# Wide hi/lo products over the paired activation halves for the attention and retention query/key groups, with both PSUM accumulators taken by one group and the task prologues adapted

A Trainium2 kernel in Tile, reviewed for correctness before it was run.

## The reference

~~~python
import jax, jax.numpy as jnp
from jax import lax
import numpy as np
D_MODEL = 2048
BATCH = 1
SEQ = 256
DEPTH = 1
RET_HEADS = 4
RET_HEAD_DIM = 256
RET_WIDTH = RET_HEADS * RET_HEAD_DIM
RET_CHUNK = 128
RET_ROPE_THETA = 10000.0
MOBA_HEADS = 8
MOBA_HEAD_DIM = 128
MOBA_WIDTH = MOBA_HEADS * MOBA_HEAD_DIM
MOBA_BLOCK = 256
MOBA_TOPK = 3
MOBA_Q_CHUNK = 64
ROPE_THETA = 500000.0
ROT_DIM = MOBA_HEAD_DIM // 4
D_FF = 5632
CONV_WIDTH = 3
EPS = 1e-6
IN_SIZES = (RET_WIDTH, RET_WIDTH, RET_WIDTH, RET_WIDTH,
            MOBA_WIDTH, MOBA_WIDTH, MOBA_WIDTH,
            D_MODEL, D_MODEL)
IN_TOTAL = sum(IN_SIZES)
kernel_name = "hybrid_retention_moba_convffn"
def rmsnorm(x, w):
    xf = x.astype(jnp.float32)
    y = xf * lax.rsqrt(jnp.mean(xf * xf, axis=-1, keepdims=True) + EPS)
    return (y * w.astype(jnp.float32)).astype(x.dtype)
def rotary(x, rot_dim, theta):
    S = x.shape[1]
    pos = jnp.arange(S, dtype=jnp.float32)
    inv_freq = jnp.asarray(theta, jnp.float32) ** (-jnp.arange(0, rot_dim, 2, dtype=jnp.float32) / rot_dim)
    ang = pos[:, None] * inv_freq[None, :]
    cos = jnp.cos(ang)[None, :, None, :]
    sin = jnp.sin(ang)[None, :, None, :]
    xr = x[..., :rot_dim].astype(jnp.float32)
    x1, x2 = jnp.split(xr, 2, axis=-1)
    rot = jnp.concatenate([x1 * cos - x2 * sin, x2 * cos + x1 * sin], axis=-1).astype(x.dtype)
    return jnp.concatenate([rot, x[..., rot_dim:]], axis=-1)
def retention(q, k, v):
    B, S, H, dk = q.shape
    dv = v.shape[-1]
    C = RET_CHUNK
    N = S // C
    q = q.astype(jnp.float32)
    k = k.astype(jnp.float32) * (dk ** -0.5)
    v = v.astype(jnp.float32)
    log_g = jnp.log1p(-jnp.exp2(-5.0 - jnp.arange(H, dtype=jnp.float32)))
    i = jnp.arange(C, dtype=jnp.float32)
    diff = i[:, None] - i[None, :]
    causal = diff >= 0
    decay = jnp.where(causal[None], jnp.exp(log_g[:, None, None] * jnp.where(causal, diff, 0.0)[None]), 0.0)
    xi = jnp.exp(log_g[:, None] * (i[None, :] + 1.0))
    zeta = jnp.exp(log_g[:, None] * (C - 1.0 - i[None, :]))
    g_chunk = jnp.exp(log_g * C)
    def to_chunks(t):
        return t.reshape(B, N, C, H, t.shape[-1]).transpose(1, 0, 3, 2, 4)
    def step(state, xs):
        qc, kc, vc = xs
        scores = jnp.einsum('bhqd,bhkd->bhqk', qc, kc) * decay[None]
        inner = jnp.einsum('bhqk,bhkd->bhqd', scores, vc)
        cross = jnp.einsum('bhqd,bhde->bhqe', qc, state) * xi[None, :, :, None]
        new_state = state * g_chunk[None, :, None, None] + jnp.einsum(
            'bhkd,bhke->bhde', kc * zeta[None, :, :, None], vc)
        return new_state, inner + cross
    init = jnp.zeros((B, H, dk, dv), jnp.float32)
    _, out = lax.scan(step, init, (to_chunks(q), to_chunks(k), to_chunks(v)))
    return out.transpose(1, 0, 3, 2, 4).reshape(B, S, H, dv)
def moba_attention(q, k, v):
    B, S, H, d = q.shape
    dtype = q.dtype
    BS = MOBA_BLOCK
    Cq = MOBA_Q_CHUNK
    NB = -(-S // BS)
    S_pad = NB * BS
    NQ = S // Cq
    topk = min(MOBA_TOPK, NB)
    scale = d ** -0.5
    qh = q.transpose(0, 2, 1, 3)
    pad = ((0, 0), (0, 0), (0, S_pad - S), (0, 0))
    kb = jnp.pad(k.transpose(0, 2, 1, 3), pad).reshape(B, H, NB, BS, d)
    vb = jnp.pad(v.transpose(0, 2, 1, 3), pad).reshape(B, H, NB, BS, d)
    kmean = jnp.mean(kb.astype(jnp.float32), axis=3)
    q_all = qh.reshape(B, H, NQ, Cq, d).transpose(0, 2, 1, 3, 4).reshape(B * NQ, H, Cq, d)
    b_idx = jnp.repeat(jnp.arange(B, dtype=jnp.int32), NQ)
    n_idx = jnp.tile(jnp.arange(NQ, dtype=jnp.int32), B)
    hh = jnp.arange(H)[:, None, None]
    def step(args):
        qc, b, n = args
        kb_b, vb_b, km_b = kb[b], vb[b], kmean[b]
        q0 = n * Cq
        cb = q0 // BS
        qpos = q0 + jnp.arange(Cq)
        bscore = jnp.einsum('hqd,hnd->hqn', qc.astype(jnp.float32), km_b)
        past = jnp.arange(NB) < cb
        bscore = jnp.where(past[None, None, :], bscore, -jnp.inf)
        _, idx = lax.top_k(bscore, topk)
        valid = idx < cb
        k_sel = kb_b[hh, idx]
        v_sel = vb_b[hh, idx]
        s_sel = jnp.einsum('hqd,hqnkd->hqnk', qc, k_sel, preferred_element_type=jnp.float32) * scale
        s_sel = jnp.where(valid[..., None], s_sel, -jnp.inf).reshape(H, Cq, topk * BS)
        k_own = lax.dynamic_index_in_dim(kb_b, cb, axis=1, keepdims=False)
        v_own = lax.dynamic_index_in_dim(vb_b, cb, axis=1, keepdims=False)
        s_own = jnp.einsum('hqd,hkd->hqk', qc, k_own, preferred_element_type=jnp.float32) * scale
        kpos = cb * BS + jnp.arange(BS)
        s_own = jnp.where((kpos[None, :] <= qpos[:, None])[None], s_own, -jnp.inf)
        p = jax.nn.softmax(jnp.concatenate([s_sel, s_own], axis=-1), axis=-1).astype(dtype)
        p_sel = p[..., :topk * BS].reshape(H, Cq, topk, BS)
        p_own = p[..., topk * BS:]
        o = jnp.einsum('hqnk,hqnkd->hqd', p_sel, v_sel) + jnp.einsum('hqk,hkd->hqd', p_own, v_own)
        return o.astype(dtype)
    out = lax.map(step, (q_all, b_idx, n_idx))
    return out.reshape(B, NQ, H, Cq, d).transpose(0, 1, 3, 2, 4).reshape(B, S, H * d)
def causal_dwconv(u, w, b):
    S = u.shape[1]
    up = jnp.pad(u, ((0, 0), (CONV_WIDTH - 1, 0), (0, 0)))
    y = b
    for j in range(CONV_WIDTH):
        y = y + w[j] * up[:, j:j + S]
    return y
def setup_inputs(seed: int = 0) -> dict:
    key = jax.random.key(seed)
    ks = jax.random.split(key, 14)
    f32 = jnp.float32
    def normal(k, shape, scale):
        return jax.random.normal(k, shape, f32) * scale
    def gain(k, shape):
        return 1.0 + 0.05 * jax.random.normal(k, shape, f32)
    return {
        "x": jax.random.normal(ks[0], (BATCH, SEQ, D_MODEL), f32),
        "attn_norm_w": gain(ks[1], (DEPTH, D_MODEL)),
        "w_in": normal(ks[2], (DEPTH, D_MODEL, IN_TOTAL), D_MODEL ** -0.5),
        "ret_norm_w": gain(ks[3], (DEPTH, RET_WIDTH)),
        "w_ret_up": normal(ks[4], (DEPTH, RET_WIDTH, D_MODEL), RET_WIDTH ** -0.5),
        "w_moba_up": normal(ks[5], (DEPTH, MOBA_WIDTH, D_MODEL), MOBA_WIDTH ** -0.5),
        "w_out": normal(ks[6], (DEPTH, D_MODEL, D_MODEL), D_MODEL ** -0.5),
        "ffn_norm_w": gain(ks[7], (DEPTH, D_MODEL)),
        "w_ffn_up": normal(ks[8], (DEPTH, D_MODEL, 2 * D_FF), D_MODEL ** -0.5),
        "conv_w": normal(ks[9], (DEPTH, CONV_WIDTH, 2 * D_FF), CONV_WIDTH ** -0.5),
        "conv_b": normal(ks[10], (DEPTH, 2 * D_FF), 0.01),
        "w_ffn_down": normal(ks[11], (DEPTH, D_FF, D_MODEL), D_FF ** -0.5),
        "final_norm_w": gain(ks[12], (D_MODEL,)),
    }
def reference(x, attn_norm_w, w_in, ret_norm_w, w_ret_up, w_moba_up, w_out,
              ffn_norm_w, w_ffn_up, conv_w, conv_b, w_ffn_down, final_norm_w):
    B, S, _ = x.shape
    split_at = [int(s) for s in np.cumsum(IN_SIZES)[:-1]]
    for l in range(DEPTH):
        h = rmsnorm(x, attn_norm_w[l])
        proj = h @ w_in[l]
        rq, rk, rv, rg, mq, mk, mv, g_ret, g_moba = jnp.split(proj, split_at, axis=-1)
        rq = rotary(rq.reshape(B, S, RET_HEADS, RET_HEAD_DIM), RET_HEAD_DIM, RET_ROPE_THETA)
        rk = rotary(rk.reshape(B, S, RET_HEADS, RET_HEAD_DIM), RET_HEAD_DIM, RET_ROPE_THETA)
        rv = rv.reshape(B, S, RET_HEADS, RET_HEAD_DIM)
        o_ret = retention(rq, rk, rv)
        o_ret = o_ret * lax.rsqrt(jnp.mean(o_ret * o_ret, axis=-1, keepdims=True) + EPS)
        o_ret = o_ret.reshape(B, S, RET_WIDTH).astype(x.dtype) * ret_norm_w[l]
        o_ret = jax.nn.silu(rg) * o_ret
        mq = rotary(mq.reshape(B, S, MOBA_HEADS, MOBA_HEAD_DIM), ROT_DIM, ROPE_THETA)
        mk = rotary(mk.reshape(B, S, MOBA_HEADS, MOBA_HEAD_DIM), ROT_DIM, ROPE_THETA)
        mv = mv.reshape(B, S, MOBA_HEADS, MOBA_HEAD_DIM)
        o_moba = moba_attention(mq, mk, mv)
        merged = jax.nn.sigmoid(g_ret) * (o_ret @ w_ret_up[l]) + jax.nn.sigmoid(g_moba) * (o_moba @ w_moba_up[l])
        x = x + merged @ w_out[l]
        h2 = rmsnorm(x, ffn_norm_w[l])
        up = causal_dwconv(h2 @ w_ffn_up[l], conv_w[l], conv_b[l])
        a, b = jnp.split(up, 2, axis=-1)
        x = x + (jax.nn.silu(a) * b) @ w_ffn_down[l]
    return rmsnorm(x, final_norm_w)
_drawn_inputs = setup_inputs
def setup_inputs(seed=0):
    import zlib
    import numpy as np
    out = dict(_drawn_inputs(seed))
    spreads = {}
    factors = {'ret_norm_w': 3.491, 'conv_b': 8.0}
    for name, (base, spread) in spreads.items():
        noise = np.random.default_rng([zlib.crc32(name.encode()), seed]).standard_normal(out[name].shape)
        drawn = base * np.exp(spread * noise) if base else spread * noise
        out[name] = __import__('jax').numpy.asarray(drawn.astype(out[name].dtype))
    for name, factor in factors.items():
        out[name] = (out[name] * factor).astype(out[name].dtype)
    return out
~~~

## The kernel before

This version passed the check below.

~~~python
from contextlib import ExitStack
import numpy as np
import concourse.bass as bass
import concourse.tile as tile
from concourse import mybir
from concourse._compat import with_exitstack
F32 = mybir.dt.float32
F32R = mybir.dt.float32r
BF16 = mybir.dt.bfloat16
AF = mybir.ActivationFunctionType
OP = mybir.AluOpType
AX = mybir.AxisListType
PSUM = bass.MemoryType.PSUM
P = 128
S = 256
NT = S // P
D = 2048
KD = D // P
RH, RD = 4, 256
MH, MD = 8, 128
DFF = 5632
NFB = DFF // P
CW = 512
EPS = 1e-6
MASKED = -1e30
V_ATTN, V_RET, V_FFN, V_CONV = 0, 16, 24, 40
NVEC = V_CONV + 4 * 2 * NFB
RAW_BUFS, PART_BUFS = 4, 4
def pieces_in():
    rw, mw = RH * RD, MH * MD
    rq, rk, rv, rg = 0, rw, 2 * rw, 3 * rw
    mq = 4 * rw
    mk, mv = mq + mw, mq + 2 * mw
    gr = mq + 3 * mw
    gm = gr + D
    out = []
    for hg in range(2):
        out.append(("mv", hg, [(mv + CW * hg, CW)]))
        for hp in range(2):
            h = 4 * hg + 2 * hp
            out.append(("mqk", h, [(b + MD * x, MD) for x in (h, h + 1) for b in (mk, mq)]))
    for hg in range(2):
        out.append(("rv", hg, [(rv + CW * hg, CW)]))
        out.append(("rg", hg, [(rg + CW * hg, CW)]))
        for h in (2 * hg, 2 * hg + 1):
            out.append(("rqk", h, [(rk + RD * h, RD), (rq + RD * h, RD)]))
    gates = [(("gr", c, [(gr + CW * c, CW)]), ("gm", c, [(gm + CW * c, CW)])) for c in range(D // CW)]
    return out, gates
def plan():
    first, gates = pieces_in()
    groups = [(k, n, "w_in", cols, D) for k, n, cols in first]
    for c in range(D // CW):
        for k, n, cols in gates[c]:
            groups.append((k, n, "w_in", cols, D))
        groups.append(("um", c, "w_moba_up", [(CW * c, CW)], MH * MD))
        groups.append(("ur", c, "w_ret_up", [(CW * c, CW)], RH * RD))
    for c in range(D // CW):
        groups.append(("wo", c, "w_out", [(CW * c, CW)], D))
    for f in range(0, NFB, 2):
        cols = [(b + P * x, P) for x in (f, f + 1) for b in (0, DFF)]
        groups.append(("up", f, "w_ffn_up", cols, D))
    for c in range(D // CW):
        groups.append(("dn", c, "w_ffn_down", [(CW * c, CW)], DFF))
    return groups
@with_exitstack
def block(ctx: ExitStack, tc: tile.TileContext, a):
    nc = tc.nc
    groups = plan()
    sb = ctx.enter_context(tc.tile_pool(name="sb", bufs=1))
    wp = ctx.enter_context(tc.tile_pool(name="wp", bufs=1))
    ps = ctx.enter_context(tc.tile_pool(name="ps", bufs=1, space=PSUM))
    banks = ExitStack()
    spare = {"att": banks.enter_context(tc.tile_pool(name="psa", bufs=1, space=PSUM))}
    px = ctx.enter_context(tc.tile_pool(name="px", bufs=1))
    left, right = ExitStack(), ExitStack()
    ctx.enter_context(tc.manual_schedule())
    def pool(stack, name, side="left"):
        return stack.enter_context(tc.tile_pool(name=name, bufs=1, side=side))
    def f32(ap):
        return ap.bitcast(F32)
    raws, parts = {}, {}
    wts = a["wts"]
    n_halves = wts.shape[0]
    def spans(n):
        step = CW if n < 2 else 2 * CW
        return [slice(c, c + step) for c in range(0, 2 * CW, step)]
    def load(n, *some):
        if n < n_halves:
            if n not in raws:
                raws[n] = wp.tile([P, 2 * CW], F32, name="raw", bufs=RAW_BUFS)
            for w in some or spans(n):
                nc.sync.dma_start(raws[n][:, w], wts[n, :, w])
    def part(n, *some):
        if n < n_halves:
            if n not in parts:
                parts[n] = [wp.tile([P, 2 * CW], F32R, name=x, bufs=PART_BUFS) for x in ("whi", "wlo")]
            for w in some or spans(n):
                split2(parts[n][0][:, w], parts[n][1][:, w], raws[n][:, w])
            if not some or some[0] == spans(n)[-1]:
                raws.pop(n)
                load(n + RAW_BUFS)
    def split2(hi, lo, full, scale=None):
        if scale is None:
            nc.scalar.activation(hi, full, AF.Copy)
            nc.vector.tensor_sub(lo, full, f32(hi))
        else:
            nc.scalar.activation(hi, full, AF.Copy, scale=scale)
            nc.vector.scalar_tensor_tensor(lo, full, scale, f32(hi), op0=OP.mult, op1=OP.subtract)
    stream, between = [], []
    def mm(out, a, b, to=between, **kw):
        to.append(lambda: nc.tensor.matmul(out, a, b, **kw))
    def mm3(out, ah, al, bh, bl, start, stop, **kw):
        mm(out, ah, bh, start=start, stop=False, **kw)
        mm(out, ah, bl, start=False, stop=False, **kw)
        mm(out, al, bh, start=False, stop=stop, **kw)
    def flip(out, full):
        between.append(lambda: nc.tensor.transpose(out, full, ident))
    def issue():
        n, m = len(stream), len(between)
        first, done = n // 3, 0
        for i, one_mm in enumerate(stream):
            one_mm()
            while done < m and done * (n - first) < (i + 1 - first) * m:
                between[done]()
                done += 1
        assert done == m
        stream.clear()
        between.clear()
    def att(name):
        return spare["att"].tile([P, 512], F32, name=name, tag="att", bufs=4)
    def second_pair():
        if "up" not in spare:
            banks.close()
            spare.pop("att")
            spare["up"] = banks.enter_context(tc.tile_pool(name="psu", bufs=1, space=PSUM))
        return spare["up"].tile([P, 2, 512], F32, name="acc2", bufs=2)
    def pair(ap):
        return ap.rearrange("p (a t) -> p a t", a=2)
    def twice(ap):
        return ap[:, None, :].to_broadcast([ap.shape[0], 2, ap.shape[1]])
    def rsqrt(name, ss, n):
        nt = ss.shape[1]
        ms = sb.tile([P, nt], F32, name=name + "ms", bufs=2)
        nc.vector.tensor_scalar(ms, ss, 1.0 / n, EPS, op0=OP.mult, op1=OP.add)
        r = sb.tile([P, nt], F32, name=name, bufs=2)
        nc.gpsimd.tensor_tensor(r, ms, mhalf[:, :nt], op=OP.pow)
        return r
    def across(r):
        t = att("across")
        for j in range(NT):
            mm(t[:, j * P:(j + 1) * P], r[:, j:j + 1].to_broadcast([P, P]), ident, start=True, stop=True)
        return t[:, :S]
    tasks = []
    def spawn(task, *args, after=0):
        def stages():
            for _ in range(after):
                yield
            rest = task(*args)
            if rest is not None:
                yield from rest
        tasks.append(stages())
    def run_tasks():
        for g in list(tasks):
            try:
                next(g)
            except StopIteration:
                tasks.remove(g)
    vec = sb.tile([P, NVEC], F32, name="vec")
    nc.scalar.dma_start(vec[:, :V_RET], a["vec"][:, :V_RET])
    ident = sb.tile([P, P], F32, name="ident")
    one = sb.tile([P, 1], F32, name="one")
    nc.gpsimd.memset(one, 1.0)
    mhalf = sb.tile([P, NT], F32, name="mhalf")
    nc.gpsimd.memset(mhalf, -0.5)
    xb = px.tile([P, KD, 2, S], F32R, name="xb")
    xh, xl = xb[:, :, 0, :], xb[:, :, 1, :]
    ot = {k: px.tile([P, 8, S], F32R, name="ot" + k) for k in ("rh", "rl", "mh", "ml")}
    orows = a["out"].rearrange("(t p) d -> p t d", p=P)
    xrows = a["x"].rearrange("(t p) d -> p t d", p=P)
    p0 = pool(right, "p0", "right")
    p1 = pool(left, "p1")
    k1 = {}
    big = {}
    xts = {}
    def load_x(k):
        xts[k] = p0.tile([P, 2, S], F32, name="xt", bufs=RAW_BUFS)
        if k:
            nc.sync.dma_start(xts[k], a["xT"][:, k:k + 2, :])
            load(k // 2) if k < 2 * RAW_BUFS else None
        else:
            for j in range(2):
                nc.sync.dma_start(xts[0][:, j, :], a["xT"][:, j, :])
                load(0, spans(0)[j])
    def part_x(k):
        if k < KD:
            for j in range(2):
                split2(xh[:, k + j, :], xl[:, k + j, :], xts[k][:, j, :], vec[:, V_ATTN + k + j:V_ATTN + k + j + 1])
                if k == 0:
                    part(0, spans(0)[j])
        k -= 2
        if 0 <= k < KD:
            t = xts.pop(k)
            if k == 0:
                k1["sq"] = p0.tile([P, 2, S], F32, name="sq")
                nc.scalar.activation(k1["sq"], t, AF.Square)
            else:
                sq = p1.tile([P, 2, S], F32, name="sqk", tag="full", bufs=2)
                nc.scalar.activation(sq, t, AF.Square)
                nc.gpsimd.tensor_add(k1["sq"], k1["sq"], sq)
            if k + 2 * RAW_BUFS < KD:
                load_x(k + 2 * RAW_BUFS)
    def setup():
        yield
        cst = {}
        nc.sync.dma_start(ident, a["ident"])
        for name, p in (("mask", P), ("rcos", P), ("rsin", P), ("mcos", P), ("msin", 32)):
            cst[name] = p0.tile([p, a[name].shape[1]], F32, name=name)
            nc.sync.dma_start(cst[name], a[name])
        k1["decay"] = p1.tile([P, RH, S], F32, name="decay")
        nc.sync.dma_start(k1["decay"], a["decay"])
        nc.sync.dma_start(vec[:, V_RET:], a["vec"][:, V_RET:])
        yield
        yield
        yield
        for name, src in (("one", ident), ("mask", cst["mask"])):
            k1[name] = p1.tile([P, P], BF16, name=name + "b")
            nc.scalar.activation(k1[name], src, AF.Copy)
        ss = att("ss")
        for t in range(NT):
            for i in range(2):
                mm(ss[:, t:t + 1], k1["sq"][:, i, t * P:(t + 1) * P], one, start=i == 0, stop=i == 1)
        yield
        k1["r1"] = rsqrt("r1", ss[:, :NT], D)
        yield
        b = across(k1["r1"])
        yield
        for name, p in (("rcos", P), ("mcos", P), ("msin", 32)):
            k1[name] = p1.tile([p, S], F32, name=name + "r")
            nc.vector.tensor_mul(k1[name], cst[name], b[:p])
        k1["rsin"] = p1.tile([P, 2, S], F32, name="rsinr")
        nc.vector.scalar_tensor_tensor(k1["rsin"][:, 0, :], cst["rsin"], -1.0, b, op0=OP.mult, op1=OP.mult)
        nc.vector.tensor_mul(k1["rsin"][:, 1, :], cst["rsin"], b)
    def keep_v(acc, vh, vl):
        for t in range(NT):
            split2(vh[:, t, :], vl[:, t, :], acc[:, t, :], k1["r1"][:, t:t + 1])
    def keep_silu(acc, out):
        for t in range(NT):
            r = k1["r1"][:, t:t + 1]
            sig = p1.tile([P, CW], F32, name="sig", tag="tmp", bufs=2)
            nc.scalar.activation(sig, acc[:, t, :], AF.Sigmoid, scale=r)
            nc.vector.scalar_tensor_tensor(out[:, t, :], acc[:, t, :], r, sig, op0=OP.mult, op1=OP.mult)
    swap16 = [(i + 16) % 32 for i in range(32)]
    def moba(acc, h, vh, vl):
        hv = slice((h % 4) * MD, (h % 4 + 1) * MD)
        full = p1.tile([P, 2, S], F32, name="mfull", tag="full", bufs=2)
        nc.vector.tensor_mul(full, pair(acc), twice(k1["mcos"]))
        sw = p1.tile([32, 2, S], F32, name="sw", tag="tmp", bufs=2)
        nc.vector.stream_shuffle(sw, pair(acc[:32]), swap16)
        nc.gpsimd.tensor_mul(sw, sw, twice(k1["msin"]))
        nc.gpsimd.tensor_add(full[:32], full[:32], sw)
        yield
        kh = p1.tile([P, 2, S], F32R, name="mh", tag="kqh", bufs=4)
        kl = p1.tile([P, 2, S], F32R, name="ml", tag="kql", bufs=4)
        split2(kh, kl, full)
        yield
        s = att("s")
        mm3(s[:, :P], kh[:, 1, :P], kl[:, 1, :P], kh[:, 0, :P], kl[:, 0, :P], True, False)
        mm(s[:, :P], k1["one"], k1["mask"], start=False, stop=True)
        mm3(s[:, P:384], kh[:, 1, P:], kl[:, 1, P:], kh[:, 0, :], kl[:, 0, :], True, False)
        mm(s[:, S:384], k1["one"], k1["mask"], start=False, stop=True)
        yield
        st = p1.tile([P, 3, 2], F32, name="st", bufs=2)
        pe = p1.tile([P, 384], F32, name="pe", bufs=2)
        rows = (slice(0, P), slice(P, 384))
        for t, w in enumerate(rows):
            nc.vector.tensor_reduce(st[:, 0, t:t + 1], s[:, w], axis=AX.X, op=OP.max, negate=True)
        nc.vector.tensor_scalar_mul(st[:, 1, :], st[:, 0, :], MD ** -0.5)
        yield
        for t, w in enumerate(rows):
            nc.scalar.activation(pe[:, w], s[:, w], AF.Exp, scale=MD ** -0.5, bias=st[:, 1, t:t + 1],
                                 accum_out=st[:, 2, t:t + 1])
        ri = p1.tile([P, 2], F32, name="ri", bufs=2)
        nc.vector.reciprocal(ri, st[:, 2, :])
        for t, w in enumerate(rows):
            nc.vector.tensor_scalar_mul(pe[:, w], pe[:, w], ri[:, t:t + 1])
        yield
        pt = att("pt")
        for b in range(3):
            w = slice(b * P, (b + 1) * P)
            flip(pt[:, w], pe[:, w])
        yield
        th = p1.tile([P, 384], F32R, name="th", bufs=2)
        tl = p1.tile([P, 384], F32R, name="tl", bufs=2)
        split2(th, tl, pt[:, :384])
        yield
        o = att("o")
        mm3(o[:, :S], vh[:, 0, hv], vl[:, 0, hv], th[:, :S], tl[:, :S], True, False)
        mm3(o[:, P:S], vh[:, 1, hv], vl[:, 1, hv], th[:, S:], tl[:, S:], False, True)
        yield
        split2(ot["mh"][:, h, :], ot["ml"][:, h, :], o[:, :S])
    def retention(acc, h, vh, vl, gate):
        hv = slice((h % 2) * RD, (h % 2 + 1) * RD)
        fulls, hs, ls = [], [], []
        for x in range(2):
            full = p1.tile([P, 2, S], F32, name="rfull", tag="full", bufs=2)
            b = p1.tile([P, 2, S], F32, name="rb", tag="tmp", bufs=2)
            nc.vector.tensor_mul(full, pair(acc[:, x, :]), twice(k1["rcos"]))
            for i in range(2):
                nc.vector.tensor_mul(b[:, i, :], pair(acc[:, x, :])[:, 1 - i, :], k1["rsin"][:, i, :])
            nc.gpsimd.tensor_add(full, full, b)
            fulls.append(full)
        yield
        for full in fulls:
            hs.append(p1.tile([P, 2, S], F32R, name="rh", tag="kqh", bufs=4))
            ls.append(p1.tile([P, 2, S], F32R, name="rl", tag="kql", bufs=4))
            split2(hs[-1], ls[-1], full)
        yield
        s = att("rs")
        for i in range(2):
            mm3(s[:, :S], hs[0][:, i, :P], ls[0][:, i, :P], hs[1][:, i, :], ls[1][:, i, :], i == 0, i == 1)
        for i in range(2):
            mm3(s[:, S:384], hs[0][:, i, P:], ls[0][:, i, P:], hs[1][:, i, P:], ls[1][:, i, P:], i == 0, i == 1)
        yield
        full = p1.tile([P, 384], F32, name="sd", tag="pe", bufs=2)
        nc.vector.tensor_mul(full[:, :S], s[:, :S], k1["decay"][:, h, :])
        nc.vector.tensor_mul(full[:, S:], s[:, S:384], k1["decay"][:, h, :P])
        yield
        th = p1.tile([P, 384], F32R, name="rth", tag="th", bufs=2)
        tl = p1.tile([P, 384], F32R, name="rtl", tag="tl", bufs=2)
        split2(th, tl, full)
        yield
        o = att("ro")
        mm3(o[:, :RD], th[:, :P], tl[:, :P], vh[:, 0, hv], vl[:, 0, hv], True, True)
        mm3(o[:, RD:], th[:, P:S], tl[:, P:S], vh[:, 0, hv], vl[:, 0, hv], True, False)
        mm3(o[:, RD:], th[:, S:], tl[:, S:], vh[:, 1, hv], vl[:, 1, hv], False, True)
        yield
        ss = p1.tile([P, NT], F32, name="rss", bufs=2)
        on = p1.tile([P, NT, RD], F32, name="on", bufs=1)
        for t in range(NT):
            nc.scalar.activation(on[:, t, :], o[:, t * RD:(t + 1) * RD], AF.Square, accum_out=ss[:, t:t + 1])
        r = rsqrt("rr", ss, RD)
        yield
        for t in range(NT):
            nc.vector.scalar_tensor_tensor(on[:, t, :], o[:, t * RD:(t + 1) * RD], r[:, t:t + 1], gate[:, t, hv],
                                           op0=OP.mult, op1=OP.mult)
        yield
        tr = att("tr")
        for i in range(2):
            for t in range(NT):
                w = slice(i * P, (i + 1) * P)
                flip(tr[:, i * S + t * P:i * S + (t + 1) * P], on[:, t, w])
        yield
        for i in range(2):
            k = 2 * h + i
            split2(ot["rh"][:, k, :], ot["rl"][:, k, :], tr[:, i * S:(i + 1) * S], vec[:, V_RET + k:V_RET + k + 1])
    def flipped(full, dsth, dstl, k0, weight):
        trs = []
        for b in range(2):
            tr = att("ftr")
            for i in range(2):
                w = slice((2 * b + i) * P, (2 * b + i + 1) * P)
                for t in range(NT):
                    flip(tr[:, i * S + t * P:i * S + (t + 1) * P], full[:, t, w])
            trs.append(tr)
        yield
        for b in range(2):
            k = k0 + 2 * b
            if weight is None:
                split2(dsth[:, k:k + 2, :], dstl[:, k:k + 2, :], pair(trs[b]))
            else:
                for i in range(2):
                    split2(dsth[:, k + i, :], dstl[:, k + i, :], trs[b][:, i * S:(i + 1) * S],
                           vec[:, weight + k + i:weight + k + i + 1])
    def keep_sig(acc, out):
        for t in range(NT):
            nc.scalar.activation(out[:, t, :], acc[:, t, :], AF.Sigmoid, scale=k1["r1"][:, t:t + 1])
    def gate_moba(acc, sig):
        nc.vector.tensor_mul(sig, acc, sig)
    def merge(acc, sigr, sigm, c):
        nc.vector.tensor_mul(sigr, acc, sigr)
        nc.vector.tensor_add(sigr, sigr, sigm)
        yield
        yield from flipped(sigr, big["mh"], big["ml"], 4 * c, None)
    def residual(acc, xp, c):
        x2 = big["x2"][:, :, c * CW:(c + 1) * CW]
        nc.vector.tensor_add(x2, acc, xp)
        yield
        for t in range(NT):
            nc.scalar.activation(acc[:, t, :], x2[:, t, :], AF.Square, accum_out=big["ss2"][:, t, c:c + 1])
        yield from flipped(x2, xh, xl, 4 * c, V_FFN)
    def second_norm():
        ss = sb.tile([P, NT], F32, name="ss2t")
        nc.vector.reduce_sum(ss, big["ss2"], axis=AX.X)
        r = rsqrt("r2", ss, D)
        yield
        b = across(r)
        yield
        big["r2b"] = sb.tile([P, S], F32, name="r2b")
        nc.vector.tensor_copy(big["r2b"], b)
    def ffn_slot(f):
        if f < 8:
            return ot["rh"][:, f, :], ot["rl"][:, f, :]
        if f < 16:
            return ot["mh"][:, f - 8, :], ot["ml"][:, f - 8, :]
        return big["gh"][:, f - 16, :], big["gl"][:, f - 16, :]
    def ffn(acc, f):
        pf = big["pf"]
        u = big["u"][f % 2]
        y = pf.tile([P, 2, S], F32, name="y", bufs=2)
        if len(acc.shape) == 2:
            full = pair(acc)
        else:
            full = y
            nc.scalar.activation(y, acc[:, :, S:], AF.Copy)
            nc.vector.tensor_add(y, acc[:, :, :S], y)
        nc.vector.tensor_mul(u[:, :, 2:], full, twice(big["r2b"]))
        yield
        cv = [vec[:, V_CONV + 4 * (f + j * NFB):V_CONV + 4 * (f + j * NFB) + 4] for j in range(2)]
        for j in range(2):
            nc.scalar.activation(y[:, j, :], u[:, j, 0:S], AF.Identity, scale=cv[j][:, 0:1], bias=cv[j][:, 3:4])
        for i in (1, 2):
            for j in range(2):
                nc.vector.scalar_tensor_tensor(y[:, j, :], u[:, j, i:i + S], cv[j][:, i:i + 1], y[:, j, :],
                                               op0=OP.mult, op1=OP.add)
        yield
        g = pf.tile([P, S], F32, name="g", bufs=2)
        nc.scalar.activation(g, y[:, 0, :], AF.Silu)
        nc.vector.tensor_mul(g, g, y[:, 1, :])
        yield
        split2(*ffn_slot(f), g)
    def last(acc, c):
        w = slice(c * CW, (c + 1) * CW)
        x3 = big["x2"][:, :, w]
        nc.vector.tensor_add(x3, acc, x3)
        yield
        for t in range(NT):
            nc.scalar.activation(acc[:, t, :], x3[:, t, :], AF.Square, accum_out=big["ss3"][:, t, c:c + 1])
        nc.vector.tensor_mul(x3, x3, big["wf"][:, None, w].to_broadcast([P, NT, CW]))
    def finish(acc, t):
        c = D // CW - 1
        w = slice(c * CW, (c + 1) * CW)
        x3 = big["x2"][:, t, :]
        ss = sb.tile([P, 1], F32, name="ss3t", bufs=2)
        nc.vector.tensor_add(x3[:, w], acc, x3[:, w])
        nc.scalar.activation(acc, x3[:, w], AF.Square, accum_out=big["ss3"][:, t, c:c + 1])
        nc.vector.reduce_sum(ss, big["ss3"][:, t, :], axis=AX.X)
        r = rsqrt("r3", ss, D)
        nc.vector.tensor_mul(x3[:, w], x3[:, w], big["wf"][:, w])
        for c in range(D // CW):
            w = slice(c * CW, (c + 1) * CW)
            if c % 2:
                nc.scalar.activation(x3[:, w], x3[:, w], AF.Copy, scale=r)
                nc.scalar.dma_start(orows[:, t, w], x3[:, w])
            else:
                nc.vector.tensor_scalar_mul(x3[:, w], x3[:, w], r)
                nc.sync.dma_start(orows[:, t, w], x3[:, w])
    now = {}
    def opened(kind, n):
        if kind in ("mv", "rv"):
            now["v"] = [p1.tile([P, NT, CW], F32R, name="v" + x, bufs=2) for x in "hl"]
        elif kind == "rg":
            now["g"] = p1.tile([P, NT, CW], F32, name="gate", bufs=1)
        elif kind == "gr":
            if n == 0:
                right.close()
                big["pg"] = pool(right, "pg", "right")
            now["sr"] = big["pg"].tile([P, NT, CW], F32, name="sr", bufs=2)
        elif kind == "gm":
            now["sm"] = big["pg"].tile([P, NT, CW], F32, name="sm", bufs=1)
        elif kind == "um":
            return ot["mh"], ot["ml"]
        elif kind == "ur":
            if n == 0:
                assert len(tasks) <= 1, len(tasks)
                left.close()
                big["pm"] = pool(left, "pm")
                big["mh"], big["ml"] = (big["pm"].tile([P, KD, S], F32R, name="mg" + x) for x in "hl")
            return ot["rh"], ot["rl"]
        elif kind == "dn" and n == 0:
            big["wf"] = big["pf"].tile([P, D], F32, name="wf")
            nc.sync.dma_start(big["wf"], a["wf"][None, :].to_broadcast([P, D]))
        elif kind == "wo":
            now["xp"] = big["pm"].tile([P, NT, CW], F32, name="xp", bufs=2)
            nc.sync.dma_start(now["xp"], xrows[:, :, n * CW:(n + 1) * CW])
            return big["mh"], big["ml"]
        return xh, xl
    def closed(kind, n, acc, more):
        if kind in ("mv", "rv"):
            spawn(keep_v, acc, *now["v"], after=2 if slot == 4 else 0)
        elif kind == "rg":
            spawn(keep_silu, acc, now["g"])
        elif kind == "mqk":
            spawn(moba, acc[:, 0, :], n, *now["v"])
            spawn(moba, acc[:, 1, :], n + 1, *now["v"], after=2)
        elif kind == "rqk":
            spawn(retention, acc, n, *now["v"], now["g"])
        elif kind == "gr":
            spawn(keep_sig, acc, now["sr"])
        elif kind == "gm":
            spawn(keep_sig, acc, now["sm"])
        elif kind == "um":
            spawn(gate_moba, acc, now["sm"])
        elif kind == "ur":
            spawn(merge, acc, now["sr"], now["sm"], n)
        elif kind == "wo":
            if n == 0:
                assert not tasks, len(tasks)
                right.close()
                pr = pool(right, "pr", "right")
                big["x2"] = pr.tile([P, NT, D], F32, name="x2")
                for k in ("ss2", "ss3"):
                    big[k] = sb.tile([P, NT, 4], F32, name=k)
            spawn(residual, acc, now["xp"], n)
            if n == D // CW - 1:
                spawn(second_norm, after=1)
        elif kind == "up":
            if n == 0:
                assert not tasks, len(tasks)
                left.close()
                pf = big["pf"] = pool(left, "pf")
                big["gh"], big["gl"] = (pf.tile([P, NFB - 16, S], F32R, name="g" + x) for x in "hl")
                big["u"] = [pf.tile([P, 2, S + 2], F32, name=f"u{i}") for i in range(2)]
                for u in big["u"]:
                    nc.vector.memset(u[:, :, 0:2], 0.0)
            pairs = [acc[:, 0, :], acc[:, 1, :]] if more is None else [acc, more]
            spawn(ffn, pairs[0], n)
            spawn(ffn, pairs[1], n + 1, after=2)
        elif kind == "dn" and n < D // CW - 1:
            spawn(last, acc, n)
    idle = p1.tile([P, 2, S], F32, name="idle", tag="tmp", bufs=2)
    nc.vector.memset(idle[:, 0, :], 0.0)
    t = att("idle")
    for _ in range(5):
        nc.tensor.matmul(t[:, :S], idle[:, 0, :P], idle[:, 0, :], start=True, stop=True)
    for n in range(RAW_BUFS):
        load_x(2 * n)
    part_x(0)
    part_x(2)
    part(1)
    spawn(setup)
    def products(kind, act, accs, kc, halves, tokens, nk):
        for h, (hi, lo) in enumerate(halves):
            for j in range(2):
                kt = 4 * kc + 2 * h + j
                begin, end = kt == 0, kt == nk - 1
                xs = ffn_slot(kt) if kind == "dn" else [x[:, kt, :] for x in act]
                if len(accs) == 4:
                    for b in range(4):
                        w = slice(j * CW + b * P, j * CW + (b + 1) * P)
                        mm(accs[b], hi[:, w], xb[:, kt, :, :], start=begin, stop=False, to=stream)
                        mm(accs[b][:, :S], lo[:, w], xs[0], start=False, stop=end, to=stream)
                elif kind in ("mqk", "rqk", "up"):
                    for b in range(4):
                        w = slice(j * CW + b * P, j * CW + (b + 1) * P)
                        mm3(accs[b // 2][:, (b % 2) * S:(b % 2 + 1) * S], hi[:, w], lo[:, w], *xs,
                            begin and b % 2 == 0, end, skip_group_check=True, to=stream)
                else:
                    w = slice(j * CW, (j + 1) * CW)
                    for t in tokens:
                        tok = slice(t * P, (t + 1) * P)
                        mm3(accs[t], xs[0][:, tok], xs[1][:, tok], hi[:, w], lo[:, w], begin, end, to=stream)
    n_slots = n_halves // 2
    slot = 0
    for kind, n, _, _, rows in groups:
        nk = rows // P
        act = opened(kind, n)
        acc = ps.tile([P, 2, 512], F32, name="acc", bufs=2)
        accs = [acc[:, t, :] for t in range(NT)]
        more = None
        if kind == "up" and n >= 2:
            more = second_pair()
            accs += [more[:, t, :] for t in range(NT)]
        if (kind, n) == groups[-1][:2]:
            accs[1] = second_pair()[:, 0, :]
        for kc in range(nk // 4):
            for h in range(2):
                part_x(4 * slot + 4 + 2 * h)
                part(2 * slot + 2 + h)
            run_tasks()
            halves = [parts.pop(2 * slot + h) for h in range(2)]
            if slot < n_slots - 2:
                products(kind, act, accs, kc, halves, range(NT), nk)
                issue()
            elif slot == n_slots - 2:
                held = halves
            else:
                for t in range(NT):
                    products(kind, act, accs, kc - 1, held, [t], nk)
                    products(kind, act, accs, kc, halves, [t], nk)
                    issue()
                    finish(accs[t], t)
            slot += 1
        closed(kind, n, acc, more)
    assert not tasks and not between
    right.close()
    left.close()
    banks.close()
def stream(inputs):
    out = []
    for _, _, name, cols, rows in plan():
        w = inputs[name].reshape(rows, -1)
        w = np.concatenate([w[:, c:c + n] for c, n in cols], axis=1)
        out.append(w.reshape(rows // 256, 2, P, CW).transpose(0, 2, 1, 3).reshape(-1, P, 2 * CW))
    return np.concatenate(out, axis=0)
def constants():
    f = np.float32
    pos = np.arange(S, dtype=f)
    def angles(rot, theta):
        inv = f(theta) ** (-np.arange(0, rot, 2, dtype=f) / f(rot))
        ang = (pos[:, None] * inv[None, :]).astype(f).T
        return np.cos(ang).astype(f), np.sin(ang).astype(f)
    rcos, rsin = angles(RD, 10000.0)
    c, s = angles(MD // 4, 500000.0)
    mcos = np.concatenate([c, c, np.ones((MD - 32, S), f)])
    msin = np.concatenate([-s, s])
    lg = np.log1p(-np.exp2(f(-5) - np.arange(RH, dtype=f))).astype(f)
    diff = pos[None, :] - pos[:P, None]
    dec = np.where(diff >= 0, np.exp(lg[:, None, None] * np.maximum(diff, 0)[None]), 0).astype(f) * f(RD ** -0.5)
    decay = dec.transpose(1, 0, 2)
    i = np.arange(P)
    mask = np.where(i[None, :] <= i[:, None], f(0), f(MASKED))
    return {"rcos": rcos, "rsin": rsin, "mcos": mcos, "msin": msin, "decay": decay,
            "ident": np.eye(P, dtype=f), "mask": mask}
def kernel(**inputs):
    import concourse.bacc as bacc
    from concourse.bass_utils import run_bass_kernel_spmd
    arr = {k: np.asarray(v) for k, v in inputs.items()}
    x = arr["x"].reshape(S, D)
    def columns(v):
        return v.reshape(-1, P).T
    conv = np.concatenate([arr["conv_w"].reshape(3, -1), arr["conv_b"].reshape(1, -1)])
    conv = conv.reshape(4, 2 * NFB, P).transpose(2, 1, 0).reshape(P, -1)
    ins = {
        "wts": stream(arr),
        "x": x,
        "xT": x.T.reshape(KD, P, S).transpose(1, 0, 2),
        "vec": np.concatenate([columns(arr["attn_norm_w"]), columns(arr["ret_norm_w"]), columns(arr["ffn_norm_w"]),
                               conv], axis=1),
        "wf": arr["final_norm_w"],
        **constants(),
    }
    nc = bacc.Bacc("TRN2", target_bir_lowering=False, num_devices=1)
    arrays, aps = {}, {}
    for name, v in ins.items():
        v = np.ascontiguousarray(v)
        arrays[f"in_{name}"] = v
        aps[name] = nc.dram_tensor(f"in_{name}", v.shape, mybir.dt.from_np(v.dtype), kind="ExternalInput").ap()
    aps["out"] = nc.dram_tensor("out_0", (S, D), F32, kind="ExternalOutput").ap()
    with tile.TileContext(nc) as tc:
        block(tc, aps)
    r = run_bass_kernel_spmd(nc, [arrays], core_ids=[0])
    return r.results[0]["out_0"].reshape(1, S, D)
~~~

## The change

The `rqk` groups and every `mqk` group after the first now use the four-bank form that `up` already had. One 512-column matmul multiplies the weight's high part by both activation halves, and a 256-column matmul adds the low part, so there are two matmuls per tile instead of three. The second pair of banks comes from the existing two-buffer `acc` tag. `summed` folds the two column halves into SBUF as soon as the group closes, so that both pairs are free for the next group. Matmuls are also ordered by bank pair and by hi/lo part.

~~~diff
--- before.py
+++ after.py
@@ -249,14 +249,23 @@
             sig = p1.tile([P, CW], F32, name="sig", tag="tmp", bufs=2)
             nc.scalar.activation(sig, acc[:, t, :], AF.Sigmoid, scale=r)
             nc.vector.scalar_tensor_tensor(out[:, t, :], acc[:, t, :], r, sig, op0=OP.mult, op1=OP.mult)
     swap16 = [(i + 16) % 32 for i in range(32)]
+    def summed(acc, name):
+        full = p1.tile([P, 2, S], F32, name=name, tag="full", bufs=2)
+        nc.scalar.activation(full, acc[:, :, S:], AF.Copy)
+        nc.vector.tensor_add(full, acc[:, :, :S], full)
+        return full
     def moba(acc, h, vh, vl):
         hv = slice((h % 4) * MD, (h % 4 + 1) * MD)
-        full = p1.tile([P, 2, S], F32, name="mfull", tag="full", bufs=2)
-        nc.vector.tensor_mul(full, pair(acc), twice(k1["mcos"]))
         sw = p1.tile([32, 2, S], F32, name="sw", tag="tmp", bufs=2)
-        nc.vector.stream_shuffle(sw, pair(acc[:32]), swap16)
+        if len(acc.shape) == 2:
+            full = p1.tile([P, 2, S], F32, name="mfull", tag="full", bufs=2)
+            kq = pair(acc)
+        else:
+            full = kq = acc
+        nc.vector.stream_shuffle(sw, kq[:32], swap16)
+        nc.vector.tensor_mul(full, kq, twice(k1["mcos"]))
         nc.gpsimd.tensor_mul(sw, sw, twice(k1["msin"]))
         nc.gpsimd.tensor_add(full[:32], full[:32], sw)
         yield
         kh = p1.tile([P, 2, S], F32R, name="mh", tag="kqh", bufs=4)
@@ -297,19 +306,17 @@
         mm3(o[:, :S], vh[:, 0, hv], vl[:, 0, hv], th[:, :S], tl[:, :S], True, False)
         mm3(o[:, P:S], vh[:, 1, hv], vl[:, 1, hv], th[:, S:], tl[:, S:], False, True)
         yield
         split2(ot["mh"][:, h, :], ot["ml"][:, h, :], o[:, :S])
-    def retention(acc, h, vh, vl, gate):
+    def retention(fulls, h, vh, vl, gate):
         hv = slice((h % 2) * RD, (h % 2 + 1) * RD)
-        fulls, hs, ls = [], [], []
-        for x in range(2):
-            full = p1.tile([P, 2, S], F32, name="rfull", tag="full", bufs=2)
+        hs, ls = [], []
+        for full in fulls:
             b = p1.tile([P, 2, S], F32, name="rb", tag="tmp", bufs=2)
-            nc.vector.tensor_mul(full, pair(acc[:, x, :]), twice(k1["rcos"]))
             for i in range(2):
-                nc.vector.tensor_mul(b[:, i, :], pair(acc[:, x, :])[:, 1 - i, :], k1["rsin"][:, i, :])
+                nc.vector.tensor_mul(b[:, i, :], full[:, 1 - i, :], k1["rsin"][:, i, :])
+            nc.vector.tensor_mul(full, full, twice(k1["rcos"]))
             nc.gpsimd.tensor_add(full, full, b)
-            fulls.append(full)
         yield
         for full in fulls:
             hs.append(p1.tile([P, 2, S], F32R, name="rh", tag="kqh", bufs=4))
             ls.append(p1.tile([P, 2, S], F32R, name="rl", tag="kql", bufs=4))
@@ -489,12 +496,13 @@
             spawn(keep_v, acc, *now["v"], after=2 if slot == 4 else 0)
         elif kind == "rg":
             spawn(keep_silu, acc, now["g"])
         elif kind == "mqk":
-            spawn(moba, acc[:, 0, :], n, *now["v"])
-            spawn(moba, acc[:, 1, :], n + 1, *now["v"], after=2)
+            heads = [acc[:, 0, :], acc[:, 1, :]] if more is None else [summed(t, "mfull") for t in (acc, more)]
+            spawn(moba, heads[0], n, *now["v"])
+            spawn(moba, heads[1], n + 1, *now["v"], after=2)
         elif kind == "rqk":
-            spawn(retention, acc, n, *now["v"], now["g"])
+            spawn(retention, [summed(t, "rfull") for t in (acc, more)], n, *now["v"], now["g"])
         elif kind == "gr":
             spawn(keep_sig, acc, now["sr"])
         elif kind == "gm":
             spawn(keep_sig, acc, now["sm"])
@@ -537,20 +545,30 @@
     part_x(0)
     part_x(2)
     part(1)
     spawn(setup)
+    def wide_products(accs, k0, halves, nk, blocks):
+        tiles = [(k0 + 2 * h + j, hl, b, slice(j * CW + b * P, j * CW + (b + 1) * P))
+                 for h, hl in enumerate(halves) for j in range(2) for b in blocks]
+        for kt, (hi, _), b, w in tiles:
+            mm(accs[b], hi[:, w], xb[:, kt, :, :], start=kt == 0, stop=False, to=stream)
+        for kt, (_, lo), b, w in tiles:
+            mm(accs[b][:, :S], lo[:, w], xb[:, kt, 0, :], start=False, stop=kt == nk - 1, to=stream)
     def products(kind, act, accs, kc, halves, tokens, nk):
+        if len(accs) == 4:
+            if kind == "up":
+                for h in range(2):
+                    wide_products(accs, 4 * kc + 2 * h, halves[h:h + 1], nk, range(4))
+            else:
+                for blocks in ((0, 1), (2, 3)):
+                    wide_products(accs, 4 * kc, halves, nk, blocks)
+            return
         for h, (hi, lo) in enumerate(halves):
             for j in range(2):
                 kt = 4 * kc + 2 * h + j
                 begin, end = kt == 0, kt == nk - 1
                 xs = ffn_slot(kt) if kind == "dn" else [x[:, kt, :] for x in act]
-                if len(accs) == 4:
-                    for b in range(4):
-                        w = slice(j * CW + b * P, j * CW + (b + 1) * P)
-                        mm(accs[b], hi[:, w], xb[:, kt, :, :], start=begin, stop=False, to=stream)
-                        mm(accs[b][:, :S], lo[:, w], xs[0], start=False, stop=end, to=stream)
-                elif kind in ("mqk", "rqk", "up"):
+                if kind in ("mqk", "rqk", "up"):
                     for b in range(4):
                         w = slice(j * CW + b * P, j * CW + (b + 1) * P)
                         mm3(accs[b // 2][:, (b % 2) * S:(b % 2 + 1) * S], hi[:, w], lo[:, w], *xs,
                             begin and b % 2 == 0, end, skip_group_check=True, to=stream)
@@ -568,8 +586,11 @@
         accs = [acc[:, t, :] for t in range(NT)]
         more = None
         if kind == "up" and n >= 2:
             more = second_pair()
+        elif kind == "rqk" or kind == "mqk" and n >= 2:
+            more = ps.tile([P, 2, 512], F32, name="acc", bufs=2)
+        if more is not None:
             accs += [more[:, t, :] for t in range(NT)]
         if (kind, n) == groups[-1][:2]:
             accs[1] = second_pair()[:, 0, :]
         for kc in range(nk // 4):
~~~

## The check

The check is the build for the chip, then a run in the instruction-level simulator with its race detector on. The run must end, and the outputs must be finite and agree with the reference within bounds. The ways it can end:

A. it passes
B. a data race: two accesses to the same memory (SBUF, PSUM or DRAM) that nothing orders, a PSUM bank conflict among them
C. a semaphore race: a wait that different increments can meet, or an increment or clear that is not ordered with a wait and can change what the wait sees
D. deadlock or hang: instructions wait on each other for ever, whether the build finds the cycle, the simulator stops, or the run times out
E. NaN or inf turns up in an output or on the way
F. wrong values: finite, but they differ from the reference by more than the check allows
G. a read of memory that was never written or still holds another tile's data, or an access out of bounds
H. the build refuses the kernel: no space, an operand or instruction that the hardware rules do not allow, or a check of the builder such as low-precision accumulation
I. the chip stops the program with an error

## The review, before the run

**PSUM space.** `ps` holds `acc` with `bufs=2` at two banks each, which is four banks. `att` holds the other four. The new `more = ps.tile([P, 2, 512], F32, name="acc", bufs=2)` shares the `acc` tag, so there is no overflow. A wide group now owns both `acc` buffers, so every earlier `acc` must be released before the group's first write to `more`.

**Release of the previous accumulator, group by group** (four slots per group):
- `mv 0` is slots 0–3. Its `keep_v` has `after=2` and reads at slot 6. `mqk 0` stays narrow, so this is safe.
- `mqk 4` starts at slot 16. `mv 1`'s `keep_v` runs in `run_tasks()` of slot 16, before the products. Safe.
- `mqk 6`, `rqk 1` and `rqk 3` follow a wide group whose `summed` was emitted in `closed`. Safe.
- `rqk 0` and `rqk 2` follow `rg`, whose `keep_silu` is emitted in the first slot before the products. Safe.
- `mqk 2` is slots 8–11 and follows the **narrow** `mqk 0`. This is the doubtful place.

**`mqk 2` in detail.** `mqk 0` closes after slot 7 with `more is None`, so `heads = [acc[:, 0, :], acc[:, 1, :]]` are still PSUM views. Head 1 is spawned with `after=2`: it yields at slots 8 and 9, and its first stage reads `acc[:, 1, :]` at slot 10 (`stream_shuffle`, then `tensor_mul`).

The buffers go `mv 0`→0, `mqk 0`→1, `mqk 2` acc→0, `mqk 2` more→1. Slot 8 issues blocks (0, 1) and then blocks (2, 3). The 17th of its 32 stream matmuls is the first write of `more`. It needs `mqk 0`'s release, so it waits for VectorE work of slot 10.

VectorE must pass slot 9 first. There `part(20)` and `part(21)` write `whi`/`wlo`. With `PART_BUFS = 4`, part 20 takes part 16's buffer and part 21 takes part 17's. Parts 16 and 17 are the operands of slot 8, blocks (2, 3) included.

The cycle has three links:
- The slot 8 matmuls into `more` wait for the slot 10 VectorE read.
- That read is queued behind the slot 9 splits.
- Those splits wait for the slot 8 matmuls to finish reading parts 16 and 17.

ScalarE stops at the same slot 9 splits. The code runs under `tc.manual_schedule()`, so VectorE should not lift the slot 10 read over the slot 9 work. With the code as written, only reordering by the scheduler would break the cycle. In the version before, `mqk 2` needed only buffer 0, and buffer 1 was next needed at slot 12.

**`full` tag, two buffers.** `summed` allocates two per wide group. The prior pair's last `split2` is at most four slots after its close and is emitted before the next `closed`. Safe.

**`tmp`, `kqh`, `kql`.** Two or four buffers, with the same lifetimes as before. Safe.

**Layouts.** `mqk` columns are k, q of head h, then k, q of h+1. `summed(acc)` gives `[k, q]` of h and `summed(more)` gives those of h+1. For `rqk`, `acc` holds both k halves and `more` both q halves, which matches `hs[0]` and `hs[1]`.

**Accumulation groups.** Each `accs[b]` is a whole bank. The `kt == 0` high product starts all 512 columns, and the low products add into `[:, :S]` afterwards. `stop` falls on the last low product. Safe.

**In-place rotary.** `retention` builds `b` from `full` before scaling `full`. `moba` shuffles before its in-place `tensor_mul`. The same-engine order is right.

**Numerics.** hi·(xh+xl) + lo·xh is the same three products as before. Safe.

**Engine rules.** `summed` gives VectorE one PSUM input. GpSimd touches SBUF only. Safe.

Least trust: the first write of `more` for `mqk 2`, against head 1 of `mqk 0` with `after=2`.

Chances: A 10%, B 2%, C 1%, D 81%, E 0.5%, F 1.5%, G 2%, H 1.5%, I 0.5%.

Forecast: D

## The result

The version deadlocked.

~~~text
DeadlockException: Deadlock detected!
Tile whi_679 (needed by I-681, InstActivation from kernel.py::104) is waiting for a slot of tag 'whi' (without tag= or offset=, a tile's tag is its name) of pool 'wp' (bufs=4); all of that tag's slots are held by whi_558, whi_564, whi_629, whi_635.
Tile acc_628 (needed by I-663, InstMatmult from kernel.py::111) is waiting for a slot of tag 'acc' (without tag= or offset=, a tile's tag is its name) of pool 'ps' (bufs=2); all of that tag's slots are held by acc_357, acc_627.
Tile raw_683 (needed by I-684, InstDMACopy from kernel.py::92) is waiting for a slot of tag 'raw' (without tag= or offset=, a tile's tag is its name) of pool 'wp' (bufs=4); all of that tag's slots are held by raw_562, raw_568, raw_633, raw_639.
If the tiles on a line above must be live at the same time, raise bufs= for their tag or give some of them another tag.
  line 670, in kernel: with tile.TileContext(nc) as tc:
~~~

## The repair

A later version passed the same check. Against the failing version:

~~~diff
--- before.py
+++ after.py
@@ -252,19 +252,17 @@
     swap16 = [(i + 16) % 32 for i in range(32)]
     def summed(acc, name):
         full = p1.tile([P, 2, S], F32, name=name, tag="full", bufs=2)
-        nc.scalar.activation(full, acc[:, :, S:], AF.Copy)
-        nc.vector.tensor_add(full, acc[:, :, :S], full)
+        if len(acc.shape) == 2:
+            nc.scalar.activation(full, pair(acc), AF.Copy)
+        else:
+            nc.scalar.activation(full, acc[:, :, S:], AF.Copy)
+            nc.vector.tensor_add(full, acc[:, :, :S], full)
         return full
-    def moba(acc, h, vh, vl):
+    def moba(full, h, vh, vl):
         hv = slice((h % 4) * MD, (h % 4 + 1) * MD)
         sw = p1.tile([32, 2, S], F32, name="sw", tag="tmp", bufs=2)
-        if len(acc.shape) == 2:
-            full = p1.tile([P, 2, S], F32, name="mfull", tag="full", bufs=2)
-            kq = pair(acc)
-        else:
-            full = kq = acc
-        nc.vector.stream_shuffle(sw, kq[:32], swap16)
-        nc.vector.tensor_mul(full, kq, twice(k1["mcos"]))
+        nc.vector.stream_shuffle(sw, full[:32], swap16)
+        nc.vector.tensor_mul(full, full, twice(k1["mcos"]))
         nc.gpsimd.tensor_mul(sw, sw, twice(k1["msin"]))
         nc.gpsimd.tensor_add(full[:32], full[:32], sw)
         yield
@@ -497,7 +495,8 @@
         elif kind == "rg":
             spawn(keep_silu, acc, now["g"])
         elif kind == "mqk":
-            heads = [acc[:, 0, :], acc[:, 1, :]] if more is None else [summed(t, "mfull") for t in (acc, more)]
+            pairs = [acc[:, 0, :], acc[:, 1, :]] if more is None else [acc, more]
+            heads = [summed(p, "mfull") for p in pairs]
             spawn(moba, heads[0], n, *now["v"])
             spawn(moba, heads[1], n + 1, *now["v"], after=2)
         elif kind == "rqk":
~~~

## Which parts matter

Each of these was run through the same check:

- only the part of the repair at lines 255 to 267 (from `nc.scalar.activation(full, acc[:, :, S:], AF.Copy)`) of the failing version: was refused by the build ("ValueError: I-645 (InstTensorTensor): ins[0], tensor 'acc_357', is in PSUM, which the Pool engine (nc.gpsimd) cannot read or write, and the compiler refuses it. Issue this instruction on nc.vector or nc.scalar, or give it a tensor in SBUF /   line 598, in block: run_tasks() /   line 165, in run_tasks: next(g)")
- only the part of the repair at lines 500 to 500 (from `heads = [acc[:, 0, :], acc[:, 1, :]] if more is None else [summed(t, "`) of the failing version: was refused by the build ("IndexError: too many indices for AP: access pattern is 2-dimensional, but 3 were indexed /   line 672, in kernel: block(tc, aps) /   line 615, in block: closed(kind, n, acc, more)")

## Why

**Place of the fault.** Two sets of lines combine. The new `elif kind == "rqk" or kind == "mqk" and n >= 2:` gives `mqk 2` a second tile of tag `acc` (`bufs=2`). The line `heads = [acc[:, 0, :], acc[:, 1, :]] if more is None else ...` still leaves the narrow `mqk 0` as PSUM views, and its second head is spawned with `after=2`.

**The numbers fit the trip.** Slots 0–3 are `mv 0`, 4–7 are `mqk 0`, 8–11 are `mqk 2`.
- Just before slot 8 `mqk 2` creates the tiles acc_627 and acc_628; a slot is given only at a tile's first write.
- Slot 8 then makes parts 18 and 19 (whi_629, whi_635). Slot 7 had made parts 16 and 17 (whi_558, whi_564), which slot 8's products read.
- Numbers 641–646 are the first stage of head 0: two tiles and four instructions.
- No other task has a matmul in this slot, so the 32 stream matmuls are 647–678. Sixteen serve blocks (0, 1). I-663 is the 17th, the first write of `more`, which is acc_628.
- Slot 9 follows with whi_679, wlo_680 and I-681, the high-part activation of part 20. The reload raw_683 and its DMA I-684 come after.

**Code order and the cycle.** In code order I-663 is in slot 8, I-681 in slot 9, and the last reads of acc_357 (`mqk 0`) in slot 10, where head 1 runs `stream_shuffle` and `tensor_mul` on VectorE.
- I-663 needs a slot that acc_357 still holds, so it waits for something later in the code.
- That later VectorE work stands behind slot 9's splits, whose `tensor_sub` reads the high part I-681 writes.
- I-681 needs the slot of part 16, whi_558. Its remaining readers are the matmuls into blocks (2, 3), which begin with I-663.

The `raw` line is a consequence. raw_683 is the reload after part 20, and it needs the buffer that part 20 has not yet read.

Before the change `mqk 2` needed one buffer, which `mv 0`'s `keep_v` had released in slot 6. The other was next needed in slot 12.

**What the repair does.** `heads = [summed(p, "mfull") for p in pairs]`, with the new branch `nc.scalar.activation(full, pair(acc), AF.Copy)`, copies both heads of `mqk 0` to SBUF when the group closes. That is after slot 7 and before I-663 in code order. acc_357 is released earlier in the code than its waiter, so the cycle is gone. This is a cure: the PSUM lifetime is really shorter.

**What the runs of parts decide.** Line 500 alone fails with an IndexError, because `summed` then indexes a two-dimensional view with three indices. Lines 255–267 alone leave `full` as a PSUM view, and the build refuses the GpSimd add on acc_357. Each half therefore needs the other.

Within lines 255–267, the simplification of `moba` looks incidental, since the old `full = kq = acc` path would take the SBUF tile. Its removal from the repair was not run.

**Not settled.** No run tried a third `acc` buffer or another matmul order. A third buffer would need two more banks, and `acc` and `att` already use all eight. Reordering blocks alone should not help, since slot 8 must write `more` in any order (not run).

## On a chip

The build stopped with the deadlock, so no program reached a chip. If the same waits were emitted in this order, the engines would hang: the Trainium skill's page on debugging hangs gives unsatisfiable dependencies as a usual cause, and its PSUM page describes the ScalarE and VectorE queues as strict FIFO. That rests on those pages and on the code order; nothing shown ran it.

## The review in hindsight

The review was right in both letter and cause. The deciding step was to check the release of the earlier accumulator group by group, instead of stopping at "four banks plus four banks fit". That singled out `mqk 2` as the only wide group that follows a narrow `mqk`, whose second head is delayed by `after=2`.

Its count held exactly. It named the 17th of 32 matmuls as the first write of `more`, and I-663 is the 17th from 647. It also named part 20 taking part 16's buffer, which is whi_679 against whi_558.

It described the slot 9 block mainly from VectorE's side. The tool names the ScalarE activation I-681 as the waiter, which the review covered only with "ScalarE stops at the same slot 9 splits". It did not follow the chain on to the `raw` reload. Neither alters the cycle it described.

## What to carry to other kernels

When a group starts to take every buffer of a tag, list for each predecessor the trip in which its last access, read or write, is emitted, and compare it with the trip of the new first write. A delayed consumer that was harmless with a spare buffer can close a cycle through another small ring, here the four-deep weight tiles. Copying the result out when the group closes, with no read or write of the accumulator left after the copy, puts the release ahead of the waiter in code order. If some producers are copied out early and others are not, check the boundary between the two kinds first.
